# A change to a kernel

A Trainium2 kernel in raw Bass. Each change is traced through the code before it is run; then its result is given, and at the end why.

## The inputs

From the reference program:

~~~python
D_MODEL = 1024
BATCH = 1
SEQ = 512
DEPTH = 1
W_A = 512
A_GROUPS = 8
A_CONV = 3
W_B = 1024
LRU_HEADS = 8
LRU_HEAD_DIM = W_B // LRU_HEADS
B_CONV = 4
LRU_C = 8.0
W_C = 512
POOL_WINDOWS = (2, 4, 8, 16)
POOL_GROUPS = len(POOL_WINDOWS)
POOL_GROUP_DIM = W_C // POOL_GROUPS
N_BRANCH = 3
SPLITS = [W_A, 2 * W_A, 3 * W_A, 3 * W_A + W_B, 3 * W_A + 2 * W_B,
          3 * W_A + 2 * W_B + W_C, 3 * W_A + 2 * W_B + W_C + D_MODEL,
          3 * W_A + 2 * W_B + W_C + 2 * D_MODEL]
IN_COLS = 3 * W_A + 2 * W_B + W_C + N_BRANCH * D_MODEL
N_GROUPS = 4
EXPERTS_PER_GROUP = 4
N_EXPERTS = N_GROUPS * EXPERTS_PER_GROUP
TOP_K = 2
D_EXPERT = 512
EPS = 1e-6
kernel_name = "hybrid_conv_lru_pool_hmoe"
_drawn_inputs = setup_inputs
def setup_inputs(seed: int = 0) -> dict:
    key = jax.random.key(seed)
    ks = jax.random.split(key, 32)
    def nrm(k, shape, scale):
        return jax.random.normal(k, shape, jnp.float32) * scale
    L, D = DEPTH, D_MODEL
    u = jax.random.uniform(ks[12], (L, W_B), jnp.float32, minval=0.9, maxval=0.999)
    sig = u ** (1.0 / LRU_C)
    lam = jnp.log(sig) - jnp.log1p(-sig)
    return {
        "x": nrm(ks[0], (BATCH, SEQ, D), 1.0),
        "norm1_g": 1.0 + nrm(ks[1], (L, D), 0.02),
        "w_in": nrm(ks[2], (L, D, IN_COLS), D ** -0.5),
        "conv_a_w": nrm(ks[3], (L, A_CONV, W_A), A_CONV ** -0.5),
        "w_a_out": nrm(ks[4], (L, W_A, D), W_A ** -0.5),
        "conv_b_w": nrm(ks[5], (L, B_CONV, W_B), B_CONV ** -0.5),
        "conv_b_b": nrm(ks[6], (L, W_B), 0.01),
        "lru_wa": nrm(ks[7], (L, LRU_HEADS, LRU_HEAD_DIM, LRU_HEAD_DIM), LRU_HEAD_DIM ** -0.5),
        "lru_ba": nrm(ks[8], (L, LRU_HEADS, LRU_HEAD_DIM), 0.01),
        "lru_wx": nrm(ks[9], (L, LRU_HEADS, LRU_HEAD_DIM, LRU_HEAD_DIM), LRU_HEAD_DIM ** -0.5),
        "lru_bx": nrm(ks[10], (L, LRU_HEADS, LRU_HEAD_DIM), 0.01),
        "lru_lambda": lam,
        "w_b_out": nrm(ks[11], (L, W_B, D), W_B ** -0.5),
        "pool_w": nrm(ks[13], (L, POOL_GROUPS, POOL_GROUP_DIM, POOL_GROUP_DIM), POOL_GROUP_DIM ** -0.5),
        "pool_scale": 1.0 + nrm(ks[14], (L, W_C), 0.02),
        "w_c_out": nrm(ks[15], (L, W_C, D), W_C ** -0.5),
        "w_o": nrm(ks[16], (L, D, D), D ** -0.5),
        "norm2_g": 1.0 + nrm(ks[17], (L, D), 0.02),
        "router_grp_w": nrm(ks[18], (L, D, N_GROUPS), D ** -0.5),
        "router_grp_b": nrm(ks[19], (L, N_GROUPS), 0.01),
        "router_exp_w": nrm(ks[20], (L, D, N_EXPERTS), D ** -0.5),
        "router_exp_b": nrm(ks[21], (L, N_EXPERTS), 0.01),
        "moe_w1": nrm(ks[22], (L, N_EXPERTS, D, D_EXPERT), D ** -0.5),
        "moe_w3": nrm(ks[23], (L, N_EXPERTS, D, D_EXPERT), D ** -0.5),
        "moe_w2": nrm(ks[24], (L, N_EXPERTS, D_EXPERT, D), D_EXPERT ** -0.5),
        "final_g": 1.0 + nrm(ks[25], (D,), 0.02),
    }
def setup_inputs(seed=0):
    import zlib
    import numpy as np
    out = dict(_drawn_inputs(seed))
    spreads = {}
    factors = {'lru_ba': 64.0,
     'lru_bx': 64.0,
     'pool_scale': 10.815,
     'router_grp_b': 19.173,
     'router_exp_b': 35.441,
     'final_g': 7.87,
     'conv_b_b': 4.33,
     'norm2_g': 3.691}
    for name, (base, spread) in spreads.items():
        noise = np.random.default_rng([zlib.crc32(name.encode()), seed]).standard_normal(out[name].shape)
        drawn = base * np.exp(spread * noise) if base else spread * noise
        out[name] = __import__('jax').numpy.asarray(drawn.astype(out[name].dtype))
    for name, factor in factors.items():
        out[name] = (out[name] * factor).astype(out[name].dtype)
    return out
~~~

## The kernel

This version passes the check below. Parts that the changes do not touch are left out, as marked.

~~~python
from contextlib import ExitStack
import concourse.bass as bass
from concourse import mybir
P = 128
SEQ, D = 512, 1024
TT = SEQ // P
KD = D // P
NE, NG, EPG = 16, 4, 4
DE = 512
N = 512
RAW_SLOTS = 6
SUB_SLOTS = 4
EXTRAS = 7
SLOTS = (NE + EXTRAS) * P
WINDOWS = (2, 4, 8, 16)
BIG = 1.0e30
EPS = 1e-6
F32, F32R = mybir.dt.float32, mybir.dt.float32r
F16, I32, U32 = mybir.dt.float16, mybir.dt.int32, mybir.dt.uint32
ALU = mybir.AluOpType
ACT = mybir.ActivationFunctionType
AX_X = mybir.AxisListType.X
MUL, ADD, SUB = ALU.mult, ALU.add, ALU.subtract
JOBS = [
# ... lines 25 to 31 left out
NJ = len(JOBS)
TITLES = []
# ... lines 34 to 36 left out
JOB = {t: i for i, t in enumerate(TITLES)}
SUBS, CHUNK_OF_JOB = [], []
# ... lines 39 to 44 left out
MIX_CHUNKS, MIX_SUBS = _c, len(SUBS)
SUBS_BEFORE = [sum(1 for s in SUBS if s[0] < j) for j in range(NJ + 1)]
assert MIX_SUBS == SUBS_BEFORE[NJ]
ROWS = {}
# ... lines 49 to 53 left out
NROWS = _r
def trunk(nc, x, norm1_g, w_in, conv_a_w, w_a_out, conv_b_w, conv_b_b, lru_wa, lru_ba, lru_wx,
# ... lines 56 to 59 left out
    def chunks_of(w):
        return w.rearrange("(c k p) (m n) -> c m p k n", p=P, k=4, n=N)
    w_in_c, w_a_c, w_b_c, w_c_c, w_o_c = (chunks_of(w[0]) for w in (w_in, w_a_out, w_b_out, w_c_out, w_o))
    w1_c = moe_w1.rearrange("l e (c k p) n -> (l e) c p k n", p=P, k=4)
    w3_c = moe_w3.rearrange("l e (c k p) n -> (l e) c p k n", p=P, k=4)
    w2_c = moe_w2.rearrange("l e (k p) (c n) -> (l e) c p k n", p=P, n=N)
    y_dram = nc.dram_tensor("expert_rows", (SLOTS, D), F32, kind="Internal").ap()
    y_blocks = y_dram.rearrange("(b p) d -> b p d", p=P)
    with ExitStack() as ctx:
        def sb(name, shape, dt=F32):
            return ctx.enter_context(nc.sbuf_tensor(name, shape, dt))
        def sem(name):
            return ctx.enter_context(nc.semaphore(name))
        ps = ctx.enter_context(nc.psum_tensor("ps", [P, 8, N], F32))
        raw = sb("raw", [P, RAW_SLOTS, 4, N])
        w_hi = sb("w_hi", [P, SUB_SLOTS, 2, N], F32R)
        w_lo = sb("w_lo", [P, SUB_SLOTS, 2, N], F32R)
        h_hi = sb("h_hi", [P, KD, SEQ], F32R)
        h_lo = sb("h_lo", [P, KD, SEQ], F32R)
        y_hi = sb("y_hi", [P, KD, SEQ], F32R)
        y_lo = sb("y_lo", [P, KD, SEQ], F32R)
        m = sb("m", [P, 4 * D])
        sg = sb("sg", [P, 4, SEQ])
        ta = sb("ta", [P, 4, SEQ])
        tb = sb("tb", [P, 4, SEQ])
        tc = sb("tc", [P, 4, SEQ])
        td = sb("td", [P, 4, SEQ])
        ident = sb("ident", [P, P])
        rows = sb("rows", [NROWS, P])
        cols = sb("cols", [P, NROWS])
        c8 = sb("c8", [P, 10, KD])
        inv_cnt = sb("inv_cnt", [P, 4, 16])
        stat = sb("stat", [P, 8, TT])
        ltri = sb("ltri", [P, P], F16)
        ones16 = sb("ones16", [P, P], F16)
        slot_iota = sb("slot_iota", [P, P])
        w_r = sb("w_r", [P, KD, 20])
        b_r = sb("b_r", [P, 20])
        rc = sb("rc", [P, 4, TT, NE])
        r1 = sb("r1", [P, 12, TT])
        routed16 = sb("routed16", [P, TT, NE], F16)
        cnt = sb("cnt", [P, 6, NE])
        pos_i = sb("pos_i", [P, 2, TT], I32)
        pos_rel = sb("pos_rel", [P, 2, TT])
        pos_two = sb("pos_two", [P, 2, TT])
        tick = sb("tick", [P, 1], F16)
        xtra_at = sb("xtra_at", [P, EXTRAS + 2, TT])
        eps_col = sb("eps_col", [P, 1])
        xtra = sb("xtra", [1, 8, NE])
        xtra_n = sb("xtra_n", [1, 8])
        xtra_i = sb("xtra_i", [1, 9], I32)
        m_rows = m[:, :].rearrange("p (t d) -> p t d", d=D)
        mt = m[:, :].rearrange("p (k s) -> p k s", s=SEQ)
        flat = {n: t[:, :, :].rearrange("p a b -> p (a b)") for n, t in (("ta", ta), ("tb", tb), ("tc", tc), ("td", td))}
        norm2_row, final_row = flat["tb"][:, 0:D], flat["tb"][:, D:2 * D]
        h2_nat = [flat["td"][:, 0:D], flat["td"][:, D:2 * D]]
        h2_t = [flat["tc"][:, i * D:(i + 1) * D].rearrange("p (k s) -> p k s", s=P) for i in range(2)]
        hid = flat["ta"][:, D:D + DE]
        silu = flat["ta"][:, D + DE:D + 2 * DE]
        y_out = flat["tc"][:, 0:D]
        y_last = flat["td"][:, 0:D]
        y_got = [[raw[:, t, 2 * k:2 * k + 2, :].rearrange("p a b -> p (a b)") for k in range(2)] for t in range(TT)]
        rt = sg[:, 1:3, :].rearrange("p a (b t e) -> p (a b) t e", t=TT, e=NE)
        logit = sg[:, 3, 0:20 * TT].rearrange("p (t e) -> p t e", e=20)
        slot_tab = sg[:, 0, 0:(NE + EXTRAS + 2) * TT].rearrange("p (b t) -> p b t", t=TT)
        one_hot = h_hi[:, 4:4 + TT, 2 * P:4 * P]
        hid_t_hi, hid_t_lo = h_hi[:, 0:4, 2 * P:3 * P], h_lo[:, 0:4, 2 * P:3 * P]
# ... lines 127 to 133 left out
        def s(name):
            if name not in named:
                named[name] = sem(name)
            return named[name]
# ... lines 138 to 141 left out
        def act_reads(j):
            return sum(reader[k] in ("act", "both") for k, _, _ in JOBS[:j + 1])
        def dve_reads(j):
            return sum(reader[k] in ("dve", "both") for k, _, _ in JOBS[:j + 1])
        def subs_by(j):
            through = SUBS_BEFORE[j] if JOBS[j][0][:5] == "lru_r" else SUBS_BEFORE[j + 1]
            return min(MIX_SUBS, max(SUBS_BEFORE[min(j + 2, NJ)], through + SUB_SLOTS))
        def wait_job(engine, j):
            kind, arg, _ = JOBS[j]
            if kind[:5] == "lru_r":
                engine.wait_ge(s("lru_r_done"), arg + 1)
            else:
                engine.wait_ge(sub_used, SUBS_BEFORE[j + 1])
        def half_bank(h):
            return ps[:, 4 + 2 * h:6 + 2 * h, :].rearrange("p a (k s) -> p (a k) s", s=2 * P)
        def half_of(tokens, h):
            return tokens[:, 4 * h:4 * h + 4, 0:2 * P]
        def gate_of(g):
            return tb if g == 5 else sg
        def bank(j, q):
            return 4 * (j % 2) + q
        def col(name, i):
            r = ROWS[name] + i
            return cols[:, r:r + 1]
        def mix_sub(i):
            j, c, half, _ = SUBS[i]
            t = raw[:, c % RAW_SLOTS, 2 * half:2 * half + 2, :]
            if JOBS[j][0] == "pool":
                return raw[:, c % RAW_SLOTS, 0:1, :], 1
            return t, 2
        ROW_PARAMS = (("conv_b_w", conv_b_w, 32), ("norm1_g", norm1_g, 8), ("conv_a_w", conv_a_w, 12),
                      ("pool_scale", pool_scale, 4), ("conv_b_b", conv_b_b, 8), ("lru_ba", lru_ba, 8),
                      ("lru_bx", lru_bx, 8), ("lru_lambda", lru_lambda, 8))
        def load_rows(engine, params, arrived):
            for name, w, k in params:
                src = w if len(w.shape) == 2 else w.rearrange("l a c -> l (a c)")
                engine.dma_start(rows[ROWS[name]:ROWS[name] + k, :],
                                 src.rearrange("l (r c) -> (l r) c", c=P)).then_inc(s(arrived), 16)
        block = ctx.enter_context(nc.Block())
        def body_base(e):
            return (MIX_CHUNKS, MIX_SUBS, 0) if isinstance(e, int) and e == 0 else (MIX_CHUNKS + 4, MIX_SUBS + 8, e - 1)
        XTRA_BASE = (MIX_CHUNKS + 6 * NE, MIX_SUBS + 12 * NE)
        @block.sync
        def _(sp):
            def load(c0, turn, dst, src, subs_before):
                slot = c0 % RAW_SLOTS
                if subs_before is not None:
                    sp.wait_ge(lo_made, subs_before)
                sp.dma_start(dst, src).then_inc(raw_in[slot], 16)
            def chunk_end(c):
                if c < MIX_CHUNKS:
                    return sum(1 for q in SUBS if q[1] <= c)
                return MIX_SUBS + 2 * (c - MIX_CHUNKS + 1)
            for t in range(TT):
                sp.dma_start(m_rows[:, t, :], x_rows[t]).then_inc(s(f"x_in{t}"), 16)
            for j, (kind, arg, n) in enumerate(JOBS):
                for i in range((n + 1) // 2):
# ... lines 199 to 226 left out
                    load(c, 0, dst, src, free)
            def expert_chunk(c0, turn, src):
                load(c0, turn, raw[:, c0 % RAW_SLOTS, :, :], src,
                     12 * turn + chunk_end(c0 - RAW_SLOTS))
            for i, w in enumerate((w1_c, w1_c, w3_c, w3_c)):
                expert_chunk(MIX_CHUNKS + i, 0, w[0, i % 2])
            def body(e, last=False):
                c0 = MIX_CHUNKS + 4
                turn = e - 1
                if not last:
                    for i, w in enumerate((w1_c, w1_c, w3_c, w3_c)):
                        expert_chunk(c0 + i, turn, w[e, i % 2])
                for i in range(2):
                    expert_chunk(c0 + (i if last else 4 + i), turn, w2_c[e - 1, i])
            with sp.Fori(1, NE) as e:
                body(e)
            body(NE, last=True)
            sp.wait_ge(s("y_last"), 2)
            sp.dma_start(y_blocks[NE - 1], y_last).then_inc(s("y_last_stored"), 16)
            sp.wait_ge(s("extras_known"), 1)
            n_extra = sp.value_load(xtra_i[0:1, 8:9], min_val=0, max_val=EXTRAS)
            with sp.If(n_extra > 0):
                with sp.Fori(0, EXTRAS) as j:
                    with sp.If(n_extra > j):
                        e = sp.value_load(xtra_i[0:1, bass.ds(j, 1)], min_val=0, max_val=NE - 1)
                        c0 = XTRA_BASE[0]
                        for i, w in enumerate((w1_c, w1_c, w3_c, w3_c, w2_c, w2_c)):
                            expert_chunk(c0 + i, j, w[e, i % 2])
            for t in range(TT):
                sp.wait_ge(s("final_rows"), t + 1)
                sp.dma_start(out_rows[t], y_got[t][0]).then_inc(s(f"stored{t}"), 16)
            for t in range(TT):
                sp.wait_ge(s(f"stored{t}"), 16)
        @block.gpsimd
        def _(pool):
            nc.gpsimd.memset(eps_col[:, :], EPS).then_inc(s("eps_made"), 1)
            nc.gpsimd.memset(ident[:, :], 0.0).then_inc(s("pool_step"), 1)
            pool.wait_ge(s("pool_step"), 1)
            nc.gpsimd.affine_select(out=ident[:, :], in_=ident[:, :], compare_op=ALU.not_equal, fill=1.0, base=0,
                                    pattern=[[-1, P]], channel_multiplier=1).then_inc(s("ident_made"), 1)
            load_rows(pool, ROW_PARAMS[4:], "more_rows_in")
            pool.dma_start(w_r[:, :, 0:NG], router_grp_w[0].rearrange("(k p) g -> p k g", p=P)).then_inc(s("router_in"), 16)
            pool.dma_start(w_r[:, :, NG:20], router_exp_w[0].rearrange("(k p) g -> p k g", p=P)).then_inc(s("router_in"), 16)
            pool.dma_start(b_r[:, 0:NG], router_grp_b.partition_broadcast(P)).then_inc(s("router_in"), 16)
            pool.dma_start(b_r[:, NG:20], router_exp_b.partition_broadcast(P)).then_inc(s("router_in"), 16)
            nc.gpsimd.iota(slot_iota[:, :], pattern=[[1, P]], base=0, channel_multiplier=0,
                           allow_small_or_imprecise_dtypes=True).then_inc(s("iotas"), 1)
            nc.gpsimd.iota(xtra_at[:, :, :], pattern=[[-P, EXTRAS + 2], [0, TT]], base=-NE * P, channel_multiplier=0,
                           allow_small_or_imprecise_dtypes=True).then_inc(s("iotas"), 1)
            nc.gpsimd.iota(rc[:, 0, :, :], pattern=[[0, TT], [1, NE]], base=-32, channel_multiplier=0,
                           allow_small_or_imprecise_dtypes=True).then_inc(s("iotas"), 1)
            nc.gpsimd.iota(rc[:, 1, :, :].rearrange("p t (g e) -> p t g e", e=EPG), pattern=[[0, TT], [1, NG], [0, EPG]],
                           base=-8, channel_multiplier=0, allow_small_or_imprecise_dtypes=True).then_inc(s("iotas"), 1)
            nc.gpsimd.iota(rc[:, 2, :, 0:NG], pattern=[[0, TT], [1, NG]], base=-8, channel_multiplier=0,
                           allow_small_or_imprecise_dtypes=True).then_inc(s("iotas"), 1)
            nc.gpsimd.iota(rc[:, 3, :, :], pattern=[[0, TT], [P, NE]], base=0, channel_multiplier=0,
                           allow_small_or_imprecise_dtypes=True).then_inc(s("iotas"), 1)
            nc.gpsimd.iota(cnt[:, 0, :], pattern=[[-P, NE]], base=(NE - 1) * P, channel_multiplier=0,
                           allow_small_or_imprecise_dtypes=True).then_inc(s("iotas"), 1)
            nc.gpsimd.iota(xtra[:, :, :], pattern=[[1, 8], [0, NE]], base=0, channel_multiplier=0,
                           allow_small_or_imprecise_dtypes=True).then_inc(s("iotas"), 1)
            nc.gpsimd.iota(inv_cnt[:, :, :], pattern=[[0, 4], [1, 16]], base=1, channel_multiplier=0,
                           allow_small_or_imprecise_dtypes=True).then_inc(s("iotas"), 1)
            nc.gpsimd.memset(ones16[:, :], 1.0).then_inc(s("pool_step"), 1)
            pool.wait_ge(s("pool_step"), 2)
            nc.gpsimd.affine_select(out=ltri[:, :], in_=ones16[:, :], compare_op=ALU.is_gt, fill=0.0, base=0,
                                    pattern=[[1, P]], channel_multiplier=-1).then_inc(s("iotas"), 1)
            flat_x = x.rearrange("b t d -> (b t) d")
            pool.wait_ge(s("y_a"), 4)
            for at in range(NE * P, SLOTS, SEQ):
                n_rows = min(SEQ, SLOTS - at)
                pool.dma_start(y_dram[at:at + n_rows, :], flat_x[0:n_rows, :]).then_inc(s(f"filled{at}"), 16)
            for at in range(NE * P, SLOTS, SEQ):
                pool.wait_ge(s(f"filled{at}"), 16)
            pool.wait_ge(s("gated"), 24)
            pool.dma_start(norm2_row, norm2_g.partition_broadcast(P)).then_inc(s("norm_rows"), 16)
            pool.dma_start(final_row, final_g.rearrange("(l d) -> l d", l=1).partition_broadcast(P)).then_inc(s("norm_rows"), 16)
            pool.wait_ge(s("m_split"), 2)
            pool.dma_start(m_rows, x_rows.rearrange("t p d -> p t d")).then_inc(s("x_again"), 16)
            def carry_waits(n):
                if not (isinstance(n, int) and n == 0):
                    pool.wait_ge(s("ticks"), n)
                nc.gpsimd.tensor_tensor(tick[:, :], ones16[:, 0:1], ones16[:, 0:1], MUL).then_inc(s("ticks"), 1)
            def store(b, n):
                pool.wait_ge(s("y_left"), n + 1)
                pool.wait_ge(s("y_right"), n + 1)
                carry_waits(n)
                pool.dma_start(y_blocks[b], y_out).then_inc(s("y_stored"), 16)
            store(0, 0)
            with pool.Fori(1, NE - 1) as e:
                store(e, e)
            def fetch(k, source):
                for t in range(TT):
                    nc.gpsimd.indirect_dma_start(out=y_got[t][k], out_offset=None, in_=source,
                                                 in_offset=bass.IndirectOffsetOnAxis(ap=pos_i[:, k, t:t + 1], axis=0)
                                                 ).then_inc(s(f"y_got{t}{k}"), 16)
# ... lines 323 to 337 left out
        def _(act):
            made = [0]
            def hi_sub(dst_slot, src, cols_n):
                nc.scalar.activation(w_hi[:, dst_slot, 0:cols_n, :], src, ACT.Copy).then_inc(hi_made, 1)
            def split_next():
                i = made[0]
                j, c, half, _ = SUBS[i]
                if JOBS[j][0].startswith("lru"):
                    act.wait_ge(s(f"lru_in{JOBS[j][1]}"), 32)
                act.wait_ge(raw_in[c % RAW_SLOTS], 16 * (c // RAW_SLOTS + 1))
                if i >= SUB_SLOTS:
                    act.wait_ge(sub_used, i - SUB_SLOTS + 1)
                t, n = mix_sub(i)
                hi_sub(i % SUB_SLOTS, t, n)
                made[0] += 1
            def split_for(j):
                while made[0] < subs_by(j):
                    split_next()
            def more(j):
                if made[0] < SUBS_BEFORE[min(j + 3, NJ)]:
                    split_next()
            def moe_hi(i0, turn, c0, k):
                c = c0 + k // 2
                act.wait_ge(raw_in[c % RAW_SLOTS], 16 * (turn + c // RAW_SLOTS + 1))
                act.wait_ge(sub_used, 12 * turn + (i0 + k - SUB_SLOTS + 1))
                hi_sub((i0 + k) % SUB_SLOTS, raw[:, c % RAW_SLOTS, 2 * (k % 2):2 * (k % 2) + 2, :], 2)
            act.wait_ge(s("eps_made"), 1)
            nc.scalar.activation(stat[:, 5, 0:1], eps_col[:, :], ACT.Sqrt).then_inc(s("table_in"), 1)
# ... lines 366 to 386 left out
            def hi_of(src, name_in, name_out, y0, src_wait=None):
                for q in range(4):
                    act.wait_ge(s(name_in), q + 1)
                    nc.scalar.activation(y_hi[:, y0 + q, :], src[:, q, :], ACT.Copy).then_inc(s(name_out), 1)
# ... lines 391 to 493 left out
            def root_of(t):
                act.wait_ge(s("x_mid"), t + 1)
                if t:
                    act.wait_ge(s("sq2"), t)
                nc.scalar.activation(flat["ta"][:, 0:D], m_rows[:, t, :], ACT.Square,
                                     accum_out=stat[:, 0, t:t + 1]).then_inc(s("sq2"), 1)
                act.wait_ge(s("ms2"), t + 1)
                nc.scalar.activation(stat[:, 2, t:t + 1], stat[:, 1, t:t + 1], ACT.Sqrt).then_inc(s("root2"), 1)
            def copy_h2_t(t):
                act.wait_ge(s("h2_turned"), t + 1)
                if t >= 2:
                    act.wait_ge(s("logits"), t - 1)
                b0 = bank(JOB["w_o0"], 2 * (t % 2))
                nc.scalar.activation(h2_t[t % 2].rearrange("p k s -> p (k s)"),
                                     ps[:, b0:b0 + 2, :].rearrange("p a b -> p (a b)"), ACT.Copy).then_inc(s("h2_t"), 1)
            def h2_hi(t):
                act.wait_ge(s("h2"), t + 1)
                nc.scalar.activation(rows_hi[:, t, :], h2_nat[t % 2], ACT.Copy).then_inc(s("h2_hi"), 1)
            c0, i0 = MIX_CHUNKS, MIX_SUBS
            root_of(0)
            root_of(1)
# ... lines 515 to 524 left out
            for k in range(4):
                moe_hi(i0, 0, c0, k)
            act.wait_ge(s("soft_in"), 1)
            nc.scalar.activation(rt[:, 14, :, 0:NG], rt[:, 13, :, 0:NG], ACT.Exp).then_inc(s("soft_exp"), 1)
            nc.scalar.activation(r1[:, 6, :], r1[:, 5, :], ACT.Exp).then_inc(s("soft_exp"), 1)
            def sel_hi(n, h, used=None):
                act.wait_ge(s("sel_got"), n + 1)
                if used is not None:
                    act.wait_ge(sub_used, used)
                nc.scalar.activation(half_of(h_hi, h), half_bank(h), ACT.Copy).then_inc(s("sel_hi"), 1)
            def silu_of(b, i, turn, first=False):
                act.wait_ge(sub_used, 12 * turn + (i + 4))
                if not first:
                    act.wait_ge(s("hid"), b)
                nc.scalar.activation(silu, ps[:, 0, :], ACT.Silu).then_inc(s("silu"), 1)
            def hid_hi(b):
                act.wait_ge(s("hid_turned"), b + 1)
                nc.scalar.activation(hid_t_hi, ps[:, 1, :].rearrange("p (k s) -> p k s", s=P),
                                     ACT.Copy).then_inc(s("hid_hi"), 1)
            def y_half(n, subs, turn, first=False):
                act.wait_ge(sub_used, 12 * turn + subs)
                if not first:
                    act.wait_ge(s("y_stored"), 16 * n)
                nc.scalar.activation(y_out[:, 0:N], ps[:, 2, :], ACT.Copy).then_inc(s("y_left"), 1)
            sel_hi(0, 0)
            sel_hi(1, 1)
            for k in range(4, 8):
                moe_hi(i0, 0, c0, k)
            silu_of(0, i0, 0, first=True)
            c1, i1 = MIX_CHUNKS + 4, MIX_SUBS + 8
            for k in range(4):
                moe_hi(i1, 0, c1, k)
            def body(e, odd, more_to_come=True, first=False, last=False):
                turn = e - 1
                hid_hi(e - 1)
# ... lines 560 to 573 left out
                if not last:
                    y_half(e - 1, i1 + 12, turn, first)
            body(1, True, first=True)
            with act.Fori(2, NE - 2, 2) as e:
                body(e, False)
                body(e + 1, True)
            body(NE - 2, False)
            body(NE - 1, True, more_to_come=False, last=True)
            act.wait_ge(sub_used, 12 * (NE - 1) + (i1 + 4))
            for half in range(2):
# ... lines 584 to 612 left out
        def _(dve):
            made = [0]
            steps = [0]
            V = nc.vector
            def link(ins):
                steps[0] += 1
                ins.then_inc(s("dve_step"), 1)
                dve.wait_ge(s("dve_step"), steps[0])
            def lo_sub(slot, src, n):
                V.tensor_tensor(w_lo[:, slot, 0:n, :], src, w_hi[:, slot, 0:n, :], SUB).then_inc(lo_made, 1)
            def split_next():
                i = made[0]
                dve.wait_ge(hi_made, i + 1)
                t, n = mix_sub(i)
                lo_sub(i % SUB_SLOTS, t, n)
                made[0] += 1
            def split_for(j):
                while made[0] < subs_by(j):
                    split_next()
            def more(j):
                if made[0] < SUBS_BEFORE[min(j + 3, NJ)]:
                    split_next()
            def moe_lo(i0, turn, c0, k):
                dve.wait_ge(hi_made, 12 * turn + (i0 + k + 1))
                c = c0 + k // 2
                lo_sub((i0 + k) % SUB_SLOTS, raw[:, c % RAW_SLOTS, 2 * (k % 2):2 * (k % 2) + 2, :], 2)
            def square(t):
                dve.wait_ge(s(f"x_in{t}"), 16)
                V.tensor_tensor_reduce(out=flat["tb"][:, t // 2 * D:(t // 2 + 1) * D], in0=m_rows[:, t, :], in1=m_rows[:, t, :],
                                       scale=1.0, scalar=0.0, op0=MUL, op1=ADD,
                                       accum_out=stat[:, 0, t:t + 1]).then_inc(s(f"sq1_{t}"), 1)
            def scale(t):
                dve.wait_ge(s("root1"), t + 1)
                link(V.reciprocal(stat[:, 3, t:t + 1], stat[:, 2, t:t + 1]))
                V.tensor_scalar(m_rows[:, t, :], m_rows[:, t, :], stat[:, 3, t:t + 1], None, MUL).then_inc(s("x_scaled"), 1)
            scale(0)
            square(1)
            scale(1)
            scale(2)
            square(3)
            scale(3)
            split_next()
            dve.wait_ge(s("rows_turned"), 1)
            V.tensor_copy(cols[:, :], ps[:, 7, 0:NROWS]).then_inc(s("cols_made"), 1)
            split_next()
            for k in range(KD):
                if k == 4 or k == 6:
                    split_next()
                dve.wait_ge(s("h_hi"), k + 1)
                V.scalar_tensor_tensor(out=h_lo[:, k, :], in0=ps[:, k, :], scalar=col("norm1_g", k),
                                       in1=h_hi[:, k, :], op0=MUL, op1=SUB).then_inc(s("h_lo"), 1)
            dve.wait_ge(s("iotas"), 10)
            for g, w in enumerate(WINDOWS):
                link(V.tensor_scalar(inv_cnt[:, g, :], inv_cnt[:, g, :], float(w), None, ALU.min))
            link(V.reciprocal(inv_cnt[:, :, :], inv_cnt[:, :, :]))
            dve.wait_ge(s("exp_lam"), 1)
            lam = cols[:, ROWS["lru_lambda"]:ROWS["lru_lambda"] + KD]
            e_, z, z2, q_ = c8[:, 1, :], c8[:, 2, :], c8[:, 3, :], c8[:, 4, :]
            link(V.tensor_scalar(z, e_, 2.0, None, ADD))
            link(V.reciprocal(z, z))
            link(V.tensor_tensor(z, z, e_, MUL))
            link(V.tensor_tensor(z2, z, z, MUL))
            link(V.tensor_scalar(q_, z2, 1.0 / 17, None, MUL))
            for d in (15, 13, 11, 9, 7, 5, 3):
                link(V.scalar_tensor_tensor(out=q_, in0=q_, scalar=1.0 / d, in1=z2, op0=ADD, op1=MUL))
            link(V.scalar_tensor_tensor(out=q_, in0=q_, scalar=1.0, in1=z, op0=ADD, op1=MUL))
            link(V.tensor_scalar(c8[:, 5, :], lam, -1.0, 0.0, MUL, ALU.max))
            link(V.scalar_tensor_tensor(out=c8[:, 6, :], in0=q_, scalar=2.0, in1=c8[:, 5, :], op0=MUL, op1=ADD))
            link(V.tensor_scalar(c8[:, 8, :], c8[:, 6, :], 8.0, None, MUL))
            V.tensor_scalar(c8[:, 9, :], c8[:, 6, :], -8.0, None, MUL).then_inc(s("c8_made"), 1)
            def lo_of(src, name_hi, name_out, y0):
                for q in range(4):
                    dve.wait_ge(s(name_hi), q + 1)
                    V.tensor_tensor(y_lo[:, y0 + q, :], src[:, q, :], y_hi[:, y0 + q, :], SUB).then_inc(s(name_out), 1)
            for j, (kind, arg, n) in enumerate(JOBS):
                split_for(j)
                title = TITLES[j]
                if kind == "a_x":
                    wait_job(dve, j)
                    for q in range(4):
                        dve.wait_ge(s("a_c"), q + 1)
                        V.tensor_tensor(tc[:, q, :], ps[:, bank(j, q), :], tb[:, q, :], MUL).then_inc(s("a_u"), 1)
                    dve.wait_ge(s("a_u"), 4)
# ... lines 696 to 811 left out
                    wait_job(dve, j)
                    dve.wait_ge(s("x_again"), 16)
                    for t in range(TT):
                        o = m_rows[:, t, 0:N]
                        V.tensor_tensor(o, o, ps[:, bank(j, t), :], ADD).then_inc(s("x_mid0"), 1)
                    dve.wait_ge(s("x_mid0"), 4)
                    dve.sem_inc(dve_read, 1)
            def h2_lo(t):
                dve.wait_ge(s("h2_hi"), t + 1)
                V.tensor_tensor(rows_lo[:, t, :], h2_nat[t % 2], rows_hi[:, t, :], SUB).then_inc(s("h2_lo"), 1)
            j = JOB["w_o1"]
            dve.wait_ge(s("norm_rows"), 32)
            for t in range(TT):
                if t < TT - 1:
                    dve.wait_ge(s("w_o_tile"), t + 1)
                else:
                    dve.wait_ge(sub_used, MIX_SUBS)
                o = m_rows[:, t, N:D]
                V.tensor_tensor(o, o, ps[:, bank(j, t), :], ADD).then_inc(s("x_mid"), 1)
                dve.wait_ge(s("sq2"), t + 1)
                V.tensor_scalar(stat[:, 1, t:t + 1], stat[:, 0, t:t + 1], 1.0 / D, EPS, MUL, ADD).then_inc(s("ms2"), 1)
                dve.wait_ge(s("root2"), t + 1)
                link(V.reciprocal(stat[:, 3, t:t + 1], stat[:, 2, t:t + 1]))
                if t >= 2:
                    dve.wait_ge(s("h2_turned"), t - 1)
                    dve.wait_ge(s("h2_hi"), t - 1)
                V.scalar_tensor_tensor(out=h2_nat[t % 2], in0=m_rows[:, t, :], scalar=stat[:, 3, t:t + 1], in1=norm2_row,
                                       op0=MUL, op1=MUL).then_inc(s("h2"), 1)
                if t:
                    h2_lo(t - 1)
            c0, i0 = MIX_CHUNKS, MIX_SUBS
            for k in range(2):
                moe_lo(i0, 0, c0, k)
            h2_lo(TT - 1)
            dve.wait_ge(s("router_in"), 64)
            lg, eg = logit[:, :, 0:NG], logit[:, :, NG:20]
            for t in range(TT):
                dve.wait_ge(s("logits"), t + 1)
                ins = V.tensor_tensor(logit[:, t, :], ps[:, bank(JOB["w_o1"], t), 0:20], b_r[:, :], ADD)
            link(ins)
            e_no, grp_of, g_no = rc[:, 0, :, :], rc[:, 1, :, :], rc[:, 2, :, 0:NG]
            def wide(v, n):
                return v.unsqueeze(2).to_broadcast([P, TT, n])
            link(V.tensor_reduce(r1[:, 0, :], lg, AX_X, ALU.max))
            link(V.tensor_tensor(rt[:, 6, :, 0:NG], lg, wide(r1[:, 0, :], NG), ALU.is_equal))
            link(V.tensor_tensor(rt[:, 6, :, 0:NG], rt[:, 6, :, 0:NG], g_no, MUL))
            link(V.tensor_reduce(r1[:, 1, :], rt[:, 6, :, 0:NG], AX_X, ALU.min))
            link(V.tensor_tensor(rt[:, 7, :, :], grp_of, wide(r1[:, 1, :], NE), ALU.is_equal))
            link(V.tensor_scalar(rt[:, 8, :, :], rt[:, 7, :, :], -1.0, BIG, ADD, MUL))
            link(V.tensor_tensor(rt[:, 8, :, :], rt[:, 8, :, :], eg, ADD))
            for k in range(2):
                if k:
                    link(V.scalar_tensor_tensor(out=rt[:, 8, :, :], in0=rt[:, 10, :, :], scalar=-3.0 * BIG, in1=rt[:, 8, :, :],
                                                op0=MUL, op1=ADD))
                link(V.tensor_reduce(r1[:, 2 + k, :], rt[:, 8, :, :], AX_X, ALU.max))
                link(V.tensor_tensor(rt[:, 9, :, :], rt[:, 8, :, :], wide(r1[:, 2 + k, :], NE), ALU.is_equal))
                link(V.tensor_tensor(rt[:, 9, :, :], rt[:, 9, :, :], e_no, MUL))
                link(V.tensor_reduce(r1[:, 4, :], rt[:, 9, :, :], AX_X, ALU.min))
                link(V.tensor_tensor(rt[:, 10 + k, :, :], e_no, wide(r1[:, 4, :], NE), ALU.is_equal))
            V.tensor_tensor(routed16[:, :, :], rt[:, 10, :, :], rt[:, 11, :, :], ADD).then_inc(s("routed"), 1)
            V.tensor_tensor(rt[:, 13, :, 0:NG], lg, wide(r1[:, 0, :], NG), SUB)
            V.tensor_tensor(r1[:, 5, :], r1[:, 3, :], r1[:, 2, :], SUB).then_inc(s("soft_in"), 1)
            dve.wait_ge(s("ranked"), 1)
            rb = bank(JOB["w_o0"], 3)
            link(V.tensor_copy(ranks, ps[:, rb, 0:(TT + 1) * NE]))
            rank, count = ranks[:, 0:TT * NE].rearrange("p (t e) -> p t e", e=NE), ranks[:, TT * NE:(TT + 1) * NE]
            link(V.scalar_tensor_tensor(out=rt[:, 12, :, :], in0=rank, scalar=1.0, in1=routed16[:, :, :], op0=ADD, op1=MUL))
            link(V.tensor_scalar(slot_tab[:, 0:NE, :].rearrange("p e t -> p t e"), rt[:, 12, :, :], -1.0, None, ADD))
            def slots(b, halves):
                if halves is not None:
                    dve.wait_ge(s("sel_got"), halves)
                V.tensor_tensor(one_hot.rearrange("p t (c s) -> p t c s", s=P),
                                slot_iota[:, :].unsqueeze(1).unsqueeze(1).to_broadcast([P, TT, 2, P]),
                                slot_tab[:, bass.ds(b, 2), :].rearrange("p c t -> p t c").unsqueeze(3).to_broadcast([P, TT, 2, P]),
                                ALU.is_equal).then_inc(s("slots"), 1)
            slots(0, None)
            link(V.tensor_scalar(cnt[:, 1, :], count, float(P), None, ALU.is_gt))
            for k in range(2, 4):
                moe_lo(i0, 0, c0, k)
            for k in (2, 3):
                link(V.scalar_tensor_tensor(out=cnt[:, 1, :], in0=count, scalar=float(k * P), in1=cnt[:, 1, :],
                                            op0=ALU.is_gt, op1=ADD))
            V.memset(cnt[:, 3, :], 1.0)
            link(V.tensor_copy(cnt[:, 4, :], cnt[:, 1, :]))
            link(V.tensor_tensor_scan(cnt[:, 2, :], cnt[:, 3, :], cnt[:, 4, :], 0.0, MUL, ADD))
            link(V.tensor_tensor(cnt[:, 5, :], cnt[:, 2, :], cnt[:, 1, :], SUB))
            link(V.scalar_tensor_tensor(out=cnt[:, 5, :], in0=cnt[:, 5, :], scalar=float(P), in1=cnt[:, 0, :], op0=MUL, op1=ADD))
            link(V.tensor_scalar(rt[:, 12, :, :], rank, float(P), None, ALU.is_ge))
            link(V.tensor_tensor(rt[:, 12, :, :], rt[:, 12, :, :], cnt[:, 5, :].unsqueeze(1).to_broadcast([P, TT, NE]), MUL))
            link(V.tensor_tensor(rt[:, 12, :, :], rt[:, 12, :, :], rc[:, 3, :, :], ADD))
            link(V.tensor_tensor(rt[:, 12, :, :], rt[:, 12, :, :], rank, ADD))
            for k in range(2):
                link(V.tensor_tensor(rt[:, 9, :, :], rt[:, 12, :, :], rt[:, 10 + k, :, :], MUL))
                link(V.tensor_reduce(pos_rel[:, k, :], rt[:, 9, :, :], AX_X, ADD))
            def sel_lo(n, h):
                dve.wait_ge(s("sel_hi"), n + 1)
                V.tensor_tensor(half_of(h_lo, h), half_bank(h), half_of(h_hi, h), SUB).then_inc(s("sel_lo"), 1)
            def hid_of(b, i, turn, first=False):
                dve.wait_ge(sub_used, 12 * turn + (i + 8))
                dve.wait_ge(s("silu"), b + 1)
                if not first:
                    dve.wait_ge(s("hid_turned"), b)
                V.tensor_tensor(hid, ps[:, 1, :], silu, MUL).then_inc(s("hid"), 1)
            def hid_lo(b):
                dve.wait_ge(s("hid_hi"), b + 1)
                V.tensor_tensor(hid_t_lo, ps[:, 1, :].rearrange("p (k s) -> p k s", s=P), hid_t_hi, SUB).then_inc(s("hid_lo"), 1)
            def y_half(n, subs, turn, first=False):
                dve.wait_ge(sub_used, 12 * turn + subs)
                if not first:
                    dve.wait_ge(s("y_stored"), 16 * n)
                V.tensor_copy(y_out[:, N:D], ps[:, 3, :]).then_inc(s("y_right"), 1)
# ... lines 923 to 952 left out
            for k in range(4, 8):
                moe_lo(i0, 0, c0, k)
            hid_of(0, i0, 0, first=True)
            for k in range(4):
                moe_lo(i1, 0, c1, k)
            def body(e, odd, more_to_come=True, first=False, last=False):
                turn = e - 1
                hid_lo(e - 1)
                for k in range(4, 8):
                    moe_lo(i1, turn, c1, k)
                if more_to_come and odd:
                    slots(e + 3, e + 3)
                for k in range(8, 12):
                    if k == 11:
                        hid_of(e, i1, turn)
                    moe_lo(i1, turn, c1, k)
                for k in range(4):
                    if more_to_come and odd and k % 2 == 0:
                        sel_lo(e + 1 + k // 2, k // 2)
                    if last and k == 2:
                        hid_lo(e)
                        y_half(e - 1, i1 + 12, turn)
                    moe_lo(i1, e, c1, k)
                if not last:
                    y_half(e - 1, i1 + 12, turn, first)
            body(1, True, first=True)
            with dve.Fori(2, NE - 2, 2) as e:
                body(e, False)
                body(e + 1, True)
            body(NE - 2, False)
            body(NE - 1, True, more_to_come=False, last=True)
            def merge_first():
                for t in range(TT):
                    o = m_rows[:, t, :]
                    dve.wait_ge(s(f"y_got{t}0"), 16)
                    V.scalar_tensor_tensor(out=o, in0=y_got[t][0], scalar=r1[:, 2, t:t + 1], in1=o,
                                           op0=MUL, op1=ADD).then_inc(s("merged_first"), 1)
# ... lines 990 to 993 left out
            with dve.If(n_extra > 0):
                with dve.Fori(0, EXTRAS) as j:
                    with dve.If(n_extra > j):
# ... lines 997 to 1001 left out
                        for k in range(8):
                            moe_lo(ix, j, cx, k)
                        hid_of(b, ix, j)
                        for k in range(8, 12):
                            moe_lo(ix, j, cx, k)
                        hid_lo(b)
                        y_half(NE - 1 + j, ix + 12, j)
            with dve.If(n_extra > 0):
                merge_first()
            def merge(t):
                o = m_rows[:, t, :]
                dve.wait_ge(s("merged_first"), t + 1)
                dve.wait_ge(s(f"y_got{t}1"), 16)
                V.scalar_tensor_tensor(out=o, in0=y_got[t][1], scalar=r1[:, 3, t:t + 1], in1=o,
                                       op0=MUL, op1=ADD).then_inc(s("merged"), 1)
            def final_of(t):
                dve.wait_ge(s("root3"), t + 1)
                link(V.reciprocal(stat[:, 7, t:t + 1], stat[:, 6, t:t + 1]))
                V.scalar_tensor_tensor(out=y_got[t][0], in0=m_rows[:, t, :], scalar=stat[:, 7, t:t + 1], in1=final_row,
                                       op0=MUL, op1=MUL).then_inc(s("final_rows"), 1)
# ... lines 1022 to 1027 left out
        def _(pe):
            T = nc.tensor
            def three(o, a_hi, a_lo, b_hi, b_lo, start, stop):
                T.matmul(o, a_hi, b_hi, start=start, stop=False)
                T.matmul(o, a_hi, b_lo, start=False, stop=False)
                return T.matmul(o, a_lo, b_hi, start=False, stop=stop)
            def turn_x(t, k):
                return T.transpose(ps[:, k, t * P:(t + 1) * P], m_rows[:, t, k * P:(k + 1) * P], ident[:, :])
# ... lines 1036 to 1040 left out
                    T.transpose(ps[:, 7, 0:NROWS], rows[:, :], ident[0:NROWS, 0:NROWS]).then_inc(s("rows_turned"), 1)
                pe.wait_ge(s("x_scaled"), t + 1)
                for k in range(KD - 1):
                    ins = turn_x(t, k)
                    if t == TT - 1:
                        ins.then_inc(s("x_turned"), 1)
            pe.wait_ge(s("cols_made"), 1)
            for t in range(TT):
                ins = turn_x(t, KD - 1)
            ins.then_inc(s("x_turned"), 1)
            def sub_ready(i):
                pe.wait_ge(lo_made, i + 1)
            def turn_h2(t):
                pe.wait_ge(s("h2"), t + 1)
                if t == 0:
                    pe.wait_ge(dve_read, dve_reads(JOB["w_o0"]))
                if t >= 2:
                    pe.wait_ge(s("h2_t"), t - 1)
                for k in range(KD):
                    ins = T.transpose(ps[:, bank(JOB["w_o0"], 2 * (t % 2) + k // 4), (k % 4) * P:(k % 4 + 1) * P],
                                      h2_nat[t % 2][:, k * P:(k + 1) * P], ident[:, :])
                ins.then_inc(s("h2_turned"), 1)
            def route(t):
                if t == 0:
                    pe.wait_ge(s("router_in"), 64)
                pe.wait_ge(s("h2_t"), t + 1)
                pe.wait_ge(s("x_mid"), t + 1)
                for k in range(KD):
                    ins = T.matmul(ps[:, bank(JOB["w_o1"], t), 0:20], h2_t[t % 2][:, k, :], w_r[:, k, :],
                                   start=(k == 0), stop=(k == KD - 1))
                ins.then_inc(s("logits"), 1)
            sub = [0]
            for j, (kind, arg, n) in enumerate(JOBS):
                if j < 2:
                    pe.wait_ge(s("h_lo"), 4 * j + 4)
                else:
                    if act_reads(j - 2):
                        pe.wait_ge(act_read, act_reads(j - 2))
                    if dve_reads(j - 2):
                        pe.wait_ge(dve_read, dve_reads(j - 2))
                if kind in ("lru_r0", "lru_i0", "lru_r1", "lru_i1", "pool"):
                    if kind == "pool":
                        pe.wait_ge(s("pooled_lo"), 4)
                        y0 = 4
                    else:
                        pe.wait_ge(s(f"x_b{arg}_lo"), 4)
                        y0 = 4 * arg
                    if kind[:5] != "lru_i":
                        sub_ready(sub[0])
                        sub[0] += 1
                    slot = (sub[0] - 1) % SUB_SLOTS
                    a = 1 if kind[:5] == "lru_i" else 0
                    for q in range(4):
                        c = slice(q * P, (q + 1) * P)
                        ins = three(ps[:, bank(j, q), :], w_hi[:, slot, a, c], w_lo[:, slot, a, c],
                                    y_hi[:, y0 + q, :], y_lo[:, y0 + q, :], True, True)
                    ins.then_inc(s("lru_r_done") if kind[:5] == "lru_r" else sub_used, 1)
                    continue
                if kind == "w_o" and arg == 1:
                    for t in range(TT):
                        for i in range(4):
                            if t == 0:
                                sub_ready(sub[0] + i)
                            for k in range(2):
                                kk = 2 * i + k
                                c = slice(t * P, (t + 1) * P)
                                slot = (sub[0] + i) % SUB_SLOTS
                                ins = three(ps[:, bank(j, t), :], h_hi[:, kk, c], h_lo[:, kk, c],
                                            w_hi[:, slot, k, :], w_lo[:, slot, k, :], kk == 0, kk == KD - 1)
                            if t == TT - 1:
                                ins.then_inc(sub_used, 1)
                        if t < TT - 1:
                            ins.then_inc(s("w_o_tile"), 1)
                        if t == 1:
                            turn_h2(0)
                        elif t == 2:
                            route(0)
                            turn_h2(1)
                    sub[0] += 4
                    route(1)
                    turn_h2(2)
                    turn_h2(3)
                    route(2)
                    route(3)
                    continue
                if kind == "a_out":
                    pe.wait_ge(s("y_a_lo"), 4)
                elif kind == "c_out":
                    pe.wait_ge(s("y_c_lo"), 4)
                elif kind == "b_out":
                    pe.wait_ge(s("y_b0_lo"), 4)
                rhs_hi, rhs_lo, y0 = (y_hi, y_lo, 4 if kind == "c_out" else 0) if "_out" in kind else (h_hi, h_lo, 0)
                for i in range(n):
                    sub_ready(sub[0])
                    if j == 0 and i > 1:
                        pe.wait_ge(s("h_lo"), 2 * i + 2)
                    if kind == "b_out" and i == 2:
                        pe.wait_ge(s("y_b1_lo"), 4)
                    if kind == "w_o":
                        pe.wait_ge(s("m_lo"), 2 * i + 2)
                    slot = sub[0] % SUB_SLOTS
                    for k in range(2):
                        kk = 2 * i + k
                        first, last = kk == 0, kk == 2 * n - 1
                        for q in range(4):
                            c = slice(q * P, (q + 1) * P)
                            if kind == "w_o":
                                ins = three(ps[:, bank(j, q), :], h_hi[:, kk, c], h_lo[:, kk, c],
                                            w_hi[:, slot, k, :], w_lo[:, slot, k, :], first, last)
                            else:
                                ins = three(ps[:, bank(j, q), :], w_hi[:, slot, k, c], w_lo[:, slot, k, c],
                                            rhs_hi[:, y0 + kk, :], rhs_lo[:, y0 + kk, :], first, last)
                    ins.then_inc(sub_used, 1)
                    sub[0] += 1
            pe.wait_ge(s("routed"), 1)
            rb = bank(JOB["w_o0"], 3)
            for t in range(TT + 1):
                o = ps[:, rb, t * NE:(t + 1) * NE]
                for u in range(min(t + 1, TT)):
                    ins = T.matmul(o, ltri[:, :] if u == t else ones16[:, :], routed16[:, u, :],
                                   start=(u == 0), stop=(u == min(t, TT - 1)))
            ins.then_inc(s("ranked"), 1)
# ... lines 1163 to 1176 left out
            def turn_hid(b, first=False):
                pe.wait_ge(s("hid"), b + 1)
                if not first:
                    pe.wait_ge(s("hid_lo"), b)
                for k in range(4):
                    ins = T.transpose(ps[:, 1, k * P:(k + 1) * P], hid[:, k * P:(k + 1) * P], ident[:, :])
                ins.then_inc(s("hid_turned"), 1)
            def up(i0, turn, k0, o, odd, halves=None):
                at = slice(odd * P, odd * P + P)
                for i in range(4):
                    if halves is not None and i % 2 == 0:
                        pe.wait_ge(s("sel_lo"), halves - 1 + i // 2)
                    pe.wait_ge(lo_made, 12 * turn + (i0 + k0 + i + 1))
                    slot = (i0 + k0 + i) % SUB_SLOTS
                    for k in range(2):
                        kk = 2 * i + k
                        ins = three(o, h_hi[:, kk, at], h_lo[:, kk, at], w_hi[:, slot, k, :], w_lo[:, slot, k, :],
                                    kk == 0, kk == KD - 1)
                    ins.then_inc(sub_used, 1)
            def down(i0, turn, k0, banks=2):
                for i in range(4):
                    pe.wait_ge(lo_made, 12 * turn + (i0 + k0 + i + 1))
                    slot = (i0 + k0 + i) % SUB_SLOTS
                    for k in range(2):
                        kk = 2 * (i % 2) + k
                        ins = three(ps[:, banks + i // 2, :], hid_t_hi[:, kk, :], hid_t_lo[:, kk, :],
                                    w_hi[:, slot, k, :], w_lo[:, slot, k, :], kk == 0, kk == 3)
                    ins.then_inc(sub_used, 1)
            def w1_of(b, odd, halves, i0, turn, first=False):
                if not first:
                    pe.wait_ge(s("silu"), b)
                up(i0, turn, 0, ps[:, 0, :], odd, halves)
            def w3_of(b, odd, i0, turn, first=False):
                if not first:
                    pe.wait_ge(s("hid_lo"), b)
                up(i0, turn, 4, ps[:, 1, :], odd)
            def w2_of(b, n, i0, turn, k0, first=False):
                pe.wait_ge(s("hid_lo"), b + 1)
                if not first:
                    pe.wait_ge(s("y_left"), n)
                    pe.wait_ge(s("y_right"), n)
                down(i0, turn, k0)
            i0, i1 = MIX_SUBS, MIX_SUBS + 8
            gather(0, 0, 1, first=True)
            gather(1, 1, first=True)
            w1_of(0, False, 2, i0, 0, first=True)
            gather(2, 0, 2)
            w3_of(0, False, i0, 0, first=True)
            def body(e, odd, pair, first=False, more_to_come=True):
                turn_hid(e - 1, first)
                w1_of(e, odd, 2 * pair + 2, i1, e - 1)
                if more_to_come:
                    gather(e + 2, int(odd), None if odd else pair + 2)
                w3_of(e, odd, i1, e - 1)
                w2_of(e - 1, e - 1, i1, e - 1, 8, first)
            body(1, True, 0, first=True)
            with pe.Fori(1, NE // 2 - 1) as pair:
                body(2 * pair, False, pair)
                body(2 * pair + 1, True, pair)
            body(NE - 2, False, NE // 2 - 1, more_to_come=False)
            body(NE - 1, True, NE // 2 - 1, more_to_come=False)
            turn_hid(NE - 1)
            pe.wait_ge(s("hid_lo"), NE)
# ... lines 1240 to 1254 left out
_INS = ["x", "norm1_g", "w_in", "conv_a_w", "w_a_out", "conv_b_w", "conv_b_b", "lru_wa", "lru_ba", "lru_wx",
        "lru_bx", "lru_lambda", "w_b_out", "pool_w", "pool_scale", "w_c_out", "w_o", "norm2_g", "router_grp_w",
        "router_grp_b", "router_exp_w", "router_exp_b", "moe_w1", "moe_w3", "moe_w2", "final_g"]
def kernel(**inputs):
# ... lines 1259 to 1264 left out
    for name in _INS:
        a = _np.ascontiguousarray(inputs[name])
        arrays[f"in_{name}_dram"] = a
        args.append(nc.dram_tensor(f"in_{name}_dram", a.shape, _mybir.dt.from_np(a.dtype), kind="ExternalInput").ap())
    args.append(nc.dram_tensor("out_0_dram", (1, SEQ, D), F32, kind="ExternalOutput").ap())
# ... lines 1270 to 1273 left out
~~~

## The check

Each version is built for the chip and then run in the instruction-level simulator with its race detector on. The run must end, and the outputs must be finite and agree with the reference within bounds. A version can fail by a data race, a semaphore race, a deadlock, NaN or inf, wrong values, a read of memory that it has not written, or a refusal by the build. The simulator fills memory that was never written with NaN and refuses most reads of bytes that still belong to an earlier tile. The race detector takes semaphore waits and drains, with what follows from them, as order. Queue order serves between TensorE's matmuls and transposes, except in the row-tile case below; on another engine it does not order a compute instruction's write after an earlier compute instruction's read, whatever the distance. It also counts as data races, when nothing orders them, two engines on one PSUM bank and 32-partition quadrant, reads included; two matmuls from different row tiles of one tiling mode into one bank and quadrant; and two Pool instructions in which different Q7 cores both read or both write the same 16 partitions, the cores being counted from each operand's start partition. A wait on an engine's compute instruction covers its earlier compute instructions. Most reads of SBUF or PSUM bytes last written under another tensor's name are refused, padding included.

## Change 1, to the kernel above

~~~diff
--- before.py
+++ after.py
@@ -92,6 +92,7 @@
         stat = sb("stat", [P, 8, TT])
         ltri = sb("ltri", [P, P], F16)
         ones16 = sb("ones16", [P, P], F16)
+        warm16 = sb("warm16", [P, N], F16)
         slot_iota = sb("slot_iota", [P, P])
         w_r = sb("w_r", [P, KD, 20])
         b_r = sb("b_r", [P, 20])
@@ -287,6 +288,7 @@
                            allow_small_or_imprecise_dtypes=True).then_inc(s("iotas"), 1)
             nc.gpsimd.iota(inv_cnt[:, :, :], pattern=[[0, 4], [1, 16]], base=1, channel_multiplier=0,
                            allow_small_or_imprecise_dtypes=True).then_inc(s("iotas"), 1)
+            nc.gpsimd.memset(warm16[:, :], 0.0).then_inc(s("iotas"), 1)
             nc.gpsimd.memset(ones16[:, :], 1.0).then_inc(s("pool_step"), 1)
             pool.wait_ge(s("pool_step"), 2)
             nc.gpsimd.affine_select(out=ltri[:, :], in_=ones16[:, :], compare_op=ALU.is_gt, fill=0.0, base=0,
@@ -840,9 +842,8 @@
                 if t:
                     h2_lo(t - 1)
             c0, i0 = MIX_CHUNKS, MIX_SUBS
-            for k in range(2):
-                moe_lo(i0, 0, c0, k)
             h2_lo(TT - 1)
+            moe_lo(i0, 0, c0, 0)
             dve.wait_ge(s("router_in"), 64)
             lg, eg = logit[:, :, 0:NG], logit[:, :, NG:20]
             for t in range(TT):
@@ -886,7 +887,7 @@
                                 ALU.is_equal).then_inc(s("slots"), 1)
             slots(0, None)
             link(V.tensor_scalar(cnt[:, 1, :], count, float(P), None, ALU.is_gt))
-            for k in range(2, 4):
+            for k in range(1, 4):
                 moe_lo(i0, 0, c0, k)
             for k in (2, 3):
                 link(V.scalar_tensor_tensor(out=cnt[:, 1, :], in0=count, scalar=float(k * P), in1=cnt[:, 1, :],
@@ -1069,6 +1070,9 @@
                     ins = T.matmul(ps[:, bank(JOB["w_o1"], t), 0:20], h2_t[t % 2][:, k, :], w_r[:, k, :],
                                    start=(k == 0), stop=(k == KD - 1))
                 ins.then_inc(s("logits"), 1)
+            def keep_warm(n):
+                for _ in range(n):
+                    T.matmul(ps[0:1, 6, :], ones16[:, 0:1], warm16[:, :], start=True, stop=True)
             sub = [0]
             for j, (kind, arg, n) in enumerate(JOBS):
                 if j < 2:
@@ -1122,6 +1126,7 @@
                     turn_h2(3)
                     route(2)
                     route(3)
+                    keep_warm(26)
                     continue
                 if kind == "a_out":
                     pe.wait_ge(s("y_a_lo"), 4)
~~~

### Trace

1. The hunks in order:
   - `warm16` [P,512] F16 is allocated, 1024 bytes per partition.
   - A Pool memset of it increments `iotas`, ahead of `ones16` and `ltri`.
   - DVE keeps `h2_lo(3)` before `moe_lo` k=0, and k=1 moves out of the early loop.
   - k=1 now runs after `slots(0, None)`, with k=2,3.
   - PE gains `keep_warm`: F16 matmuls into `ps[0:1, 6, :]`.
   - It is called 26 times after `route(3)`.

2. Space. `raw` 49152, `w_hi`+`w_lo` 32768, the h and y tensors 65536, `m` 16384, and `sg` to `td` 40960 give 204800. The small printed tensors, with 88 rows for `cols`, add 6378: 211178. With `warm16` the sum is 212202, and about 118 bytes of 32-byte rounding give 212320. The Trainium skill's SBUF page leaves about 208 KiB, 212992. The printed tensors fit, narrowly.

3. Operands of `keep_warm`. `ones16[:, 0:1]` is K=128, M=1; `warm16` is K=128, N=512; both are F16. The output is one fp32 bank at partition 0. This is legal, and `start=True, stop=True` leaves no open sum.

4. Does bank 6 hold live data? The JOBS list is left out. Column widths suggest 3 A, 4 B, 1 C and 6 gate jobs, plus 4 lru, 1 pool, 6 output and 2 `w_o`: 27. Then `w_o0` is j=25 (banks 4 to 7) and `w_o1` is j=26 (banks 0 to 3). Logits sit in banks 0 to 3. Bank 6 holds the `h2` transposes for t=1 and t=3, which ACT copies. `route(3)` waits `h2_t` >= 4, so ACT's last read is complete before the first warm matmul. Ranks use bank 7. On that inferred numbering, no reader overlaps.

5. After the warm matmuls, `gather` writes banks 4 to 7; its body is left out. Both writers are PE with K=128 operands here, and queue order serves between them. Later readers go through `sel_got`, which follows those PE instructions.

6. DVE reordering. `lo_made` still rises in order k=0,1,2,3. ACT makes hi 0 to 3 under `sub_used` thresholds up to i0, reached when `w_o1` ends, so it needs no lo of this group. PE needs k=1 only in `w1_of(0)`, after ranks. Between k=0 and k=1 DVE waits for `logits` and `ranked`; PE supplies both without `lo_made` for k=1. SP's next loads only come later. No cycle, and slot 1 is not overwritten meanwhile.

7. Count of `iotas`. Before: `slot_iota`, `xtra_at`, four `rc`, `cnt`, `xtra`, `inv_cnt` make 9, and `affine_select` into `ltri` is the 10th. Now the `warm16` memset is the 10th and `ltri` the 11th. The printed wait stays `dve.wait_ge(s("iotas"), 10)`. It covers `inv_cnt` and `warm16`, but neither `ones16` nor `ltri`.

8. Are `ones16` and `warm16` still ordered for PE? Pool waits `pool_step` >= 2 before `affine_select`, which covers both memsets. The later Pool DMA gives `x_again`; DVE waits 16, then produces `x_mid`, and `route` waits `x_mid`. So both are finished before `keep_warm` and the rank matmuls.

9. Is `ltri` ordered the same way? Its write comes after the `pool_step` wait, and no later printed Pool wait names `iotas`. The `x_again` DMA is issued after it on the queue, but issue is not completion of an earlier compute instruction. The Trainium skill's GPSIMD page says completion gates whatever waits on the instruction's semaphore, and a following Pool instruction is not held back. The DMA's semaphore tracks its own data.

10. The reader: PE waits `routed` >= 1, then issues `T.matmul(o, ltri[:, :] if u == t ...)`, starting at t=0, u=0. `routed` leads back to DVE's `iotas` >= 10, which now stops at the memset. Previously the tenth increment was the `ltri` write itself. The PE start and `gather` have left-out lines; a hidden wait for 10 would be equally short. No printed wait reaches 11.

11. Semaphore race? All `iotas` increments come from Pool in one order, so the tenth is always the memset. The threshold has a definite meaning, just the wrong one. In time `ltri` is written long before the ranks, so values would be right; the fault is one of ordering.

12. Forecast: the leading fault is the unordered Pool write and PE read of `ltri`, a data race. The remaining doubt is whether a Pool-issued DMA's completion is taken to cover the earlier `affine_select`, or an unseen wait does. The bank 6 traffic and the DVE move look closed.

Verdict before the run: it fails with a data race (chance of passing: 33 in 100).

### Result

The version failed with a data race.

~~~text
RaceCondition: Single-core race (core 0)
READ(ltri) without proper synchronization with prior op WRITE(ltri) which is Pool instruction #28, but this READ is only synchronized with Pool instructions through #27.
Prior Instruction I-323 :  PL TensorScalarAffineSelect wait:S[pool_step]>=2 out=[dt.float16@ltri_set:[[128, 128], [1, 128]]] in=[R[Pool_zero], dt.float16@ones16_set:[[128, 128], [1, 128]]] base=0 pattern=[[1, 128]] channel_multiplier=-1 compare_op=AluOpType.is_gt fill_value=nan  update:S[iotas]++1
Current Instruction I-5142 :  PE Matmult wait:S[routed]>=1 out=[dt.float32@ps_set+3584:[[4096, 128], [1, 16]]] in=[dt.float16@routed16_set:[[64, 128], [1, 16]], dt.float16@ltri_set:[[128, 128], [1, 128]]] start_tensor_calc=True stop_tensor_calc=True tile_size=(128, 128) tile_position=(0, 0) 
  Fi
~~~

## Trying a fix

Steps 7 and 10 found this fault. The message's Pool instruction #28 is the `affine_select` into `ltri`, now the eleventh `iotas` increment; the rank matmul's wait `routed` >= 1 reaches Pool only through #27. The one printed wait, `dve.wait_ge(s("iotas"), 10)`, has to count 11.

~~~diff
--- before.py
+++ after.py
@@ -664,5 +664,5 @@
                 V.scalar_tensor_tensor(out=h_lo[:, k, :], in0=ps[:, k, :], scalar=col("norm1_g", k),
                                        in1=h_hi[:, k, :], op0=MUL, op1=SUB).then_inc(s("h_lo"), 1)
-            dve.wait_ge(s("iotas"), 10)
+            dve.wait_ge(s("iotas"), 11)
             for g, w in enumerate(WINDOWS):
                 link(V.tensor_scalar(inv_cnt[:, g, :], inv_cnt[:, g, :], float(w), None, ALU.min))
~~~

Eleven increments are printed, all from Pool in one order, so the wait can be met and again covers the `ltri` write; `routed` carries that order to PE. No wait is added before Pool's increments, so no cycle is expected. The doubt left is a second fault hidden by the first: bank 6 traffic around left-out lines, or a left-out wait on `iotas`. The space total is already shown to build. Chance of passing: 91 in 100.

The patched version passed the check.

The run confirms the count of 11 and shows no second fault; the patched version was not run on a chip. The patch cures the fault: the wait again reaches the `ltri` write, as it did before the change. It gives up no overlap that the earlier kernel had and no part of the change. The moved `moe_lo` calls and the bank 6 matmuls pass only as part of the whole; no run tested either alone.

## Why change 1 failed

The deciding rule is the one in the Trainium skill's GPSIMD page: completion gates what waits on the instruction's semaphore, and a later Pool instruction is not held back by it. Before the change the tenth increment sat on the `affine_select` itself, so DVE's wait covered the write and PE inherited that order through `routed`.

On a chip the ranks come after the whole mixing phase, so a stale read is unlikely there; whether one could occur is not run.

The trace in hindsight. The forecast was right, and steps 7 and 10 decided it. Two lines of step 1 misread the diff, without effect on the forecast. DVE does not keep `h2_lo(3)` before `moe_lo` k=0: before the change k=0 and k=1 stood ahead of it, and the change moves both behind it. And `keep_warm` is called once, with `keep_warm(26)`, which issues 26 matmuls. The result settles step 12's doubt: neither a Pool-issued DMA nor an unseen wait covers the `affine_select`. The offset 3584 = 7 × 512 puts the ranks in bank 7, which agrees with the parity that step 4 inferred from the left-out JOBS list. Steps 4, 5 and 10 touched left-out lines; the patched version's pass shows only that the checker accepts the bank 6 matmuls and the moved `moe_lo`. The space sum recounts to 212202 and 212320.

To carry over. When an instruction that increments a shared counting semaphore is inserted before existing ones, recount every wait on it and ask which buffer's write the old threshold now leaves out, including readers on other engines that inherit that wait.
